# A change to a kernel

A Trainium2 kernel in Tile for eight cores. Each change is traced through the code before it is run; then its result is given, and at the end why.

## The inputs

From the reference program:

~~~python
D_MODEL = 2048
BATCH = 1
SEQ = 256
DEPTH = 2
N_A_LAYERS = DEPTH // 2
N_B_LAYERS = DEPTH - N_A_LAYERS
BLK = 128
ROPE_THETA = 500000.0
NORM_EPS = 1e-6
A_HEAD_DIM = 128
A_HEADS = D_MODEL // A_HEAD_DIM
A_ROT_DIM = A_HEAD_DIM // 4
A_GROUPS = ((128, 1), (512, 4), (2048, 16))
N_A_GROUPS = len(A_GROUPS)
A_GROUP_WIDTH = A_HEADS * A_HEAD_DIM
B_HEADS = D_MODEL // 128
B_NOPE_DIM = 128
B_ROPE_DIM = 64
B_V_DIM = 128
B_Q_LORA = 512
B_KV_LORA = 512
FFN_HIDDEN = -(-(8 * D_MODEL) // (3 * 256)) * 256
kernel_name = 'yoco_dilated_mla_hybrid'
_drawn_inputs = setup_float32
def setup_float32(seed: int = 0) -> dict:
    key = jax.random.key(0)
    ks = jax.random.split(key, 16)
    def w(k, shape, fan_in):
        return jax.random.normal(k, shape, jnp.float32) * fan_in ** -0.5
    def gain(k, shape):
        return 1.0 + 0.02 * jax.random.normal(k, shape, jnp.float32)
    a_cols = N_A_GROUPS * 3 * A_GROUP_WIDTH
    return {
        'x': jax.random.normal(ks[0], (BATCH, SEQ, D_MODEL), jnp.float32),
        'attn_norm_g': gain(ks[1], (DEPTH, D_MODEL)),
        'ffn_norm_g': gain(ks[2], (DEPTH, D_MODEL)),
        'a_w_qkv': w(ks[3], (N_A_LAYERS, D_MODEL, a_cols), D_MODEL),
        'a_w_o': w(ks[4], (N_A_LAYERS, A_GROUP_WIDTH, D_MODEL), A_GROUP_WIDTH),
        'kv_norm_g': gain(ks[5], (D_MODEL,)),
        'b_w_kv_a': w(ks[6], (D_MODEL, B_KV_LORA + B_ROPE_DIM), D_MODEL),
        'b_kv_a_norm_g': gain(ks[7], (B_KV_LORA,)),
        'b_w_kv_b': w(ks[8], (B_KV_LORA, B_HEADS * (B_NOPE_DIM + B_V_DIM)), B_KV_LORA),
        'b_w_q_a': w(ks[9], (N_B_LAYERS, D_MODEL, B_Q_LORA), D_MODEL),
        'b_q_a_norm_g': gain(ks[10], (N_B_LAYERS, B_Q_LORA)),
        'b_w_q_b': w(ks[11], (N_B_LAYERS, B_Q_LORA, B_HEADS * (B_NOPE_DIM + B_ROPE_DIM)), B_Q_LORA),
        'b_w_o': w(ks[12], (N_B_LAYERS, B_HEADS * B_V_DIM, D_MODEL), B_HEADS * B_V_DIM),
        'ffn_w_gu': w(ks[13], (DEPTH, D_MODEL, 2 * FFN_HIDDEN), D_MODEL),
        'ffn_w_down': w(ks[14], (DEPTH, FFN_HIDDEN, D_MODEL), FFN_HIDDEN),
        'final_norm_g': gain(ks[15], (D_MODEL,)),
    }
def setup_float32(seed=0):
    import zlib
    import numpy as np
    out = dict(_drawn_inputs(seed))
    spreads = {}
    factors = {'attn_norm_g': 6.712,
     'ffn_norm_g': 2.72,
     'kv_norm_g': 8.0,
     'b_kv_a_norm_g': 8.0,
     'b_q_a_norm_g': 8.0,
     'final_norm_g': 2.747}
    for name, (base, spread) in spreads.items():
        noise = np.random.default_rng([zlib.crc32(name.encode()), seed]).standard_normal(out[name].shape)
        drawn = base * np.exp(spread * noise) if base else spread * noise
        out[name] = __import__('jax').numpy.asarray(drawn.astype(out[name].dtype))
    for name, factor in factors.items():
        out[name] = (out[name] * factor).astype(out[name].dtype)
    return out
def setup_inputs():
    return {k: jnp.asarray(v).astype(jnp.bfloat16) for k, v in setup_float32(0).items()}
~~~

## The kernel

This version passes the check below. Parts that the changes do not touch are left out, as marked.

~~~python
import ml_dtypes
import numpy as np
import concourse.bass as bass
from concourse import mybir
ALL = ("core_a", "core_b", "hbm")
DT = mybir.dt
F32, F32R, BF16, FP16, U16 = DT.float32, DT.float32r, DT.bfloat16, DT.float16, DT.uint16
ACTF = mybir.ActivationFunctionType
ALU = mybir.AluOpType
AX = mybir.AxisListType
EPS = 1e-6
D = 2048
HID = 704
NEG = -1e30
# ... lines 15 to 29 left out
def _tables():
# ... lines 31 to 40 left out
    rope = np.concatenate([ropea, ropeb], 1).reshape(2, 128, 192).transpose(1, 0, 2)
    q = np.arange(256)[:, None]
    k = np.arange(256)[None, :]
    ms = [(k <= q) & (q - k <= 128), (k <= q) & ((q - k) % 4 == 0), (k <= q) & ((q - k) % 16 == 0)]
    ms = [np.where(m, 0.0, NEG).astype(np.float32) for m in ms]
# ... lines 46 to 48 left out
    masks = np.concatenate([m0, m1], 1)
    return np.ascontiguousarray(rope), np.ascontiguousarray(masks).astype(ml_dtypes.bfloat16)
def kernel(tc, ins, outs):
    nc = tc.nc
    out = outs[0]
    V, S, G, T = nc.vector, nc.scalar, nc.gpsimd, nc.tensor
    pid = nc.sync.partition_id()
    pidv = nc.vector.partition_id()
    rope_np, mask_np = _tables()
    rope_d = nc.inline_tensor(rope_np, name="rope_c")
    mask_d = nc.inline_tensor(mask_np, name="mask_c")
    x = ins["x"]
    from contextlib import ExitStack
    ET = mybir.EngineType
    with ExitStack() as es:
        cp = es.enter_context(tc.sbuf_pool(name="const", bufs=1))
        pm = es.enter_context(tc.psum_pool(name="pm", bufs=1))
        n_ps = [0]
        def ps(shape, dtype=F32, tag="mm"):
            n_ps[0] += 1
            return pm.tile(shape, dtype, name=f"{tag}{n_ps[0]}", tag=tag, bufs=4)
        def st(shape, dtype, name, **kw):
            return cp.tile(shape, dtype, name=name, **kw)
        def k1(shape, dtype, name):
            return st(shape, dtype, name, tag="k1", bufs=6)
        def k2(shape, dtype, name):
# ... lines 75 to 81 stand in the diff
        def ring(name, uses=1):
            i = free_slots.pop(0)
            slot_of[name], refs[name] = i, uses
            return rp.tile([128, 1536], U16, name=name, offset=i * 3072)
        def used(name):
            refs[name] -= 1
            if refs[name] == 0:
                free_slots.append(slot_of[name])
                pump()
        queue = []
        arr = {}
        dma = [1500.0]
        def pump():
            while queue and queue[0][0]():
                queue.pop(0)[1]()
# ... lines 97 to 101 left out
        clock = [0.0]
# ... lines 103 to 146 left out
        def pe(cols):
            return ("pe", cols * 0.513)
        def w(ns):
            return ("w", ns)
        def rel(tag, n=1):
            live[tag] -= n
        recvP = [st([128, 8 * 258], U16, f"recvP{t}") for t in range(2)]
        recvQ = [st([128, 8 * 258], U16, f"recvQ{t}") for t in range(2)]
        def rview(tile, w_):
            return tile[:, : 8 * w_].rearrange("p (r f) -> p r f", r=8)
        loads = []
        def ld(out_, in_, limit=None, key=None):
            n = 2
            for d in out_.shape:
                n *= d
            dma[0] = max(dma[0], clock[0] + 1500) + n / 330.0
            if key is not None:
                arr[key] = dma[0]
            i = nc.sync.dma_start(out=out_, in_=in_)
            if limit is not None and len(loads) >= limit:
# ... lines 167 to 172 stand in the diff
        identf = st([128, 128], F32, "identf")
        G.memset(identf[:], 0.0)
        G.affine_select(out=identf[:], in_=identf[:], compare_op=ALU.not_equal, fill=1.0, base=0, pattern=[[-1, 128]], channel_multiplier=1)
        identb = st([128, 128], BF16, "identb")
        V.tensor_copy(identb[:], identf[:])
        identh = st([128, 128], FP16, "identh")
        V.tensor_copy(identh[:], identf[:])
        mhalf = st([128, 2], F32, "mhalf")
        V.memset(mhalf[:], -0.5)
        onesb = st([128, 1], BF16, "onesb")
        V.memset(onesb[:], 1.0)
        grow = st([32, 128], BF16, "grow")
        nc.scalar.dma_start(out=grow[0:16, :], in_=ins["attn_norm_g"][0, :].rearrange("(c p) -> c p", p=128))
        xb = [recvQ[t][:, 0:D].bitcast(BF16) for t in range(2)]
        junk = [recvP[t][:, 0:D].bitcast(BF16) for t in range(2)]
        ld(xb[0][:, 0:1024], x[0, 0:128, 0:1024])
        ld(xb[0][:, 1024:2048], x[0, 0:128, 1024:2048])
        gf = st([128, 32], F32, "gf")
        G_FFN, G_KV, G_C, G_A1 = 16, 20, 22, 30
        wq = ins["a_w_qkv"][0].rearrange("(k p) (j c) -> p k j c", p=128, j=9)
        wst, wr = {}, {}
        wst_live = [0]
        def load_qkv(g, k):
            if k % 2 == 0:
                wst[g, k] = wst[g, k + 1] = ring(f"wst{g}_{k // 2}", 2)
                wst_live[0] += 1
            w_ = wst[g, k][:, (k % 2) * 768:(k % 2 + 1) * 768].bitcast(BF16)
            ld(w_.rearrange("p (j c) -> p j c", j=3), wq[:, k, g * 3:g * 3 + 3, bass.ds(pid * 256, 256)], key=("w", g, k))
        for k in range(4):
# ... lines 202 to 220 stand in the diff
        wo_src = [ins[n][0].rearrange("(h p) c -> p h c", p=128) for n in ("a_w_o", "b_w_o")]
        gu_src = [ins["ffn_w_gu"][l].rearrange("(k p) (j c) -> p k j c", p=128, j=2) for l in range(2)]
        def load_wo(l, q):
            n = 6 if q < 2 else 4
            w_ = ring(f"wo{l}{q}", 2)[:, 0:n * 256].bitcast(BF16).rearrange("p (h c) -> p h c", h=n)
            ld(w_, wo_src[l][:, 6 * q:6 * q + n, :], LIM, key=("wo", l, q))
            wo[l].append(w_)
        def load_gu(l, k):
            w_ = ring(f"gu{l}_{k}", 2)[:, 0:2 * HID].bitcast(BF16).rearrange("p (j c) -> p j c", j=2)
            ld(w_, gu_src[l][:, k, :, bass.ds(pid * HID, HID)], LIM, key=("gu", l, k))
            gu[l].append(w_)
# ... lines 232 to 241 stand in the diff
            return dn[l][n * 2 + j // 3][:kk, j % 3, :]
        xr_t = [ring(f"xr{i}") for i in range(6)]
        def xr(c, t):
            v = xr_t[c // 3][:].bitcast(F32R).rearrange("p (a b) -> p a b", a=3)
# ... lines 246 to 262 stand in the diff
            V.tensor_scalar_add(ss[:], ss[:], EPS)
            G.tensor_tensor(out=rstdx[t][:], in0=ss[:], in1=mhalf[:, 0:1], op=ALU.pow)
            V.tensor_scalar_mul(rstdxs[t][:], rstdx[t][:], SCALE_A)
        hT = [[st([128, 2, 128], F32, f"h{l}T{t}") for t in range(2)] for l in range(2)]
        gsel = st([128, 1], F32, "gsel")
# ... lines 268 to 273 stand in the diff
        def late_consts():
            p = ps([128, 32], BF16, "c")
            T.transpose(p[:], grow[:], identb[0:32, 0:32])
            V.tensor_copy(gf[:, 16:32], p[:, 16:32])
            V.tensor_copy(gsel[:], gf[:, bass.ds(pidv + G_C, 1)])
            yield "ld", ("xo",)
            for t in range(2):
                yield "c", 1
                p = ps([128, 2, 128], BF16, "c")
                for b in range(2):
                    T.transpose(p[:, b, :], xo[:, t, b * 128:(b + 1) * 128], identb[:])
                V.tensor_copy(hT[0][t][:], p[:])
                rel("c")
                yield pe(256)
            arr["h0",] = clock[0]
        qT, kT, vA = {}, {}, {}
        for g in range(3):
            kT[g] = k2([128, 2, 256], F32, f"kT{g}")
            for t in range(2):
                qT[g, t] = k1([128, 2, 128], F32, f"qT{g}{t}")
                vA[g, t] = h5([128, 256], FP16, f"vA{g}{t}")
        def rope_apply(src, nh, hd, cosw, sinw, tmpname, dst, eng=None):
            e = eng or V
            h = hd // 2
            t1 = st([128, nh, hd], F32, tmpname + "a", tag=tmpname + "a", bufs=2)
            t2 = st([128, nh, hd], F32, tmpname + "b", tag=tmpname + "b", bufs=2)
            e.tensor_mul(t1[:], src, cosw.unsqueeze(1).to_broadcast([128, nh, hd]))
            e.tensor_mul(t2[:, :, 0:h], src[:, :, h:hd], sinw[:, 0:h].unsqueeze(1).to_broadcast([128, nh, h]))
# ... lines 302 to 312 stand in the diff
                w_ = wst[g, k][:, (k % 2) * 768:(k % 2 + 1) * 768].bitcast(BF16)
                e = (0, 1, 0, 2)[k % 4]
                if e == 2:
                    G.tensor_copy(r, w_)
                elif e == 1:
                    S.activation(out=r, in_=w_, func=ACTF.Copy)
                else:
                    V.tensor_copy(r, w_)
                wr[g, k] = r
                if k % 2 == 1:
                    wst_live[0] -= 1
                used(f"wst{g}_{k // 2}")
        def qkv_mm(g, k, t, pq, pv):
            r = wr[g, k]
            T.matmul(pq[:], lhsT=xr(k, t), rhs=r[:, 0:512], start=k == 0, stop=k == 15)
            T.matmul(pv[:], lhsT=xr(k, t), rhs=r[:, 512:768], start=k == 0, stop=k == 15)
# ... lines 329 to 335 stand in the diff
        def qkv_out(g, t, pq, pv):
            qk = k2([128, 4, 128], F32, f"qk{g}{t}")
            S.activation(out=qk[:, 0:2, :], in_=pq[:, 0:256].rearrange("p (a b) -> p a b", a=2), func=ACTF.Copy, scale=rstdxs[t][:])
            V.tensor_scalar_mul(qk[:, 2:4, :], pq[:, 256:512].rearrange("p (a b) -> p a b", a=2), rstdx[t][:])
            S.activation(out=vA[g, t][:], in_=pv[:], func=ACTF.Copy, scale=rstdx[t][:])
            rel("mm", 2)
            rope_apply(qk[:, :, 0:32], 4, 32, rope[:, t, 0:32], rope[:, t, 32:64], "ropa", qk[:, :, 0:32])
            yield w(2000)
            yield "c", 1
            p = ps([128, 4, 128], F32, "c")
            for j in range(4):
                T.transpose(p[:, j, :], qk[:, j, :], identf[:])
            S.copy(qT[g, t][:], p[:, 0:2, :])
            V.tensor_copy(kT[g][:, :, t * 128:(t + 1) * 128], p[:, 2:4, :])
            rel("c")
            yield pe(1024)
            if t == 0:
                if g == 0:
                    yield "c", 2
                    for h in range(2):
                        scA[h] = ps([128, 512], F32, "c")
                        T.matmul(scA[h][:, 0:384], lhsT=identb[:], rhs=masks[:, 0:384], start=True, stop=False)
# ... lines 358 to 365 left out
        def gather(dst, src, w_):
# ... lines 367 to 369 left out
            cc.remote_dma_broadcast_einops(rview(dst, w_), src, remote_sem=sem, repeat="R p f -> S p R f")
            cc.wait_inc(sem, 16, acquire=[dst[:]])
        def alltoall(dst, src, w_):
# ... lines 373 to 375 left out
            cc.remote_dma_broadcast_einops(rview(dst, w_), src, remote_sem=sem, rearrange="R p S f -> S p R f")
            cc.wait_inc(sem, 16, acquire=[dst[:]])
        XW = 2600
        def softmax(scs, n, name):
            nm = st([128, 2], F32, name + "m", tag="nm", bufs=4)
            for i, (sc, _) in enumerate(scs):
# ... lines 382 to 385 left out
            pr = st([128, 768], FP16, name + "p", tag="prob", bufs=2)
            l = st([128, 2], F32, name + "l", tag="l", bufs=4)
            o = 0
            for i, (sc, wd) in enumerate(scs):
                S.activation(out=pr[:, o:o + wd], in_=sc, func=ACTF.Exp, bias=m, scale=1.0, accum_out=l[:, i:i + 1])
                o += wd
            return pr, l
        def softmax2(pr, l, n, parts, name):
            if parts == 2:
                V.tensor_tensor(out=l[:, 0:1], in0=l[:, 0:1], in1=l[:, 1:2], op=ALU.add)
            rl = st([128, 1], F32, name + "r", tag="rl", bufs=4)
            V.reciprocal(rl[:], l[:, 0:1])
# ... lines 398 to 404 stand in the diff
            pT = st([128, 6, 128], FP16, name, tag="pT", bufs=2)
            if cp_:
                V.tensor_copy(pT[:, :nb, :], pt[:, :nb, :])
            else:
                S.copy(pT[:, :nb, :], pt[:, :nb, :])
            return pT
        def attnA0():
            sm = [softmax([(scA[h][:, 0:384], 384)], 384, f"A0{h}") for h in range(2)]
# ... lines 413 to 436 stand in the diff
                sa, sb = ps([128, 512], F32, "c"), ps([128, 256], F32, "c")
                T.matmul(sa[:], lhsT=identb[:], rhs=masks[:, 512:1024], start=True, stop=False)
                T.matmul(sb[:], lhsT=identb[:], rhs=masks[:, 1024:1280], start=True, stop=False)
                yield pe(768)
                for g in range(3):
                    o = sa[:, g * 256:(g + 1) * 256] if g < 2 else sb[:]
                    T.matmul(o, lhsT=qT[g, 1][:, h, :], rhs=kT[g][:, h, :], start=False, stop=g >= 1)
                    yield pe(1024)
                sm = softmax([(sa[:], 512), (sb[:], 256)], 768, f"A1{h}")
# ... lines 446 to 475 stand in the diff
                    T.matmul(pb, lhsT=wo[l][hd // 6][:, hd % 6, b * 128:(b + 1) * 128], rhs=rv[:, hd // 2, (hd % 2) * 128:(hd % 2 + 1) * 128], start=hd == 0, stop=hd == 15)
# ... lines 477 to 492 stand in the diff
            s = st([128, 1], F32, name + "s", tag="rs_s", bufs=4)
            V.reduce_sum(out=s[:], in_=rv.bitcast(F32).rearrange("p r f -> p (r f)"), axis=AX.X)
            return s
        ISPLIT = ((0, 384), (384, 704))
        def ffn(l, t, src, dst):
            yield "prio", 1
            rv = rview(src, 258)
            s = part_sum(rv[:, :, 256:258], f"f{l}{t}")
            r = st([128, 4], F32, f"fr{l}{t}", tag="fr", bufs=4)
            G.tensor_tensor(out=r[:, 0:1], in0=s[:], in1=mhalf[:, 0:1], op=ALU.pow)
            act = k2([128, HID], FP16, f"act{l}{t}")
            aT = k2([128, 6, 128], FP16, f"aT{l}{t}")
            part = st([128, 8, 256], U16, f"part{l}{t}", tag=f"part{t}", bufs=1)
# ... lines 506 to 518 stand in the diff
                pg, pu = ps([128, 512]), ps([128, 512])
                for k in range(16):
                    lhsT = rv[:, k // 2, (k % 2) * 128:(k % 2 + 1) * 128].bitcast(FP16)
                    yield "ld", ("gu", l, k)
                    w_ = gu[l][k]
                    T.matmul(pg[:, :n], lhsT=lhsT, rhs=w_[:, 0, c0:c1], start=k == 0, stop=k == 15)
                    T.matmul(pu[:, :n], lhsT=lhsT, rhs=w_[:, 1, c0:c1], start=k == 0, stop=k == 15)
                    if i == 1:
                        used(f"gu{l}_{k}")
                    yield pe(2 * n)
                    if i == 0 and k == 3:
                        V.tensor_scalar_mul(r[:, 1:2], r[:, 0:1], 0.5)
                        V.tensor_tensor(out=r[:, 2:3], in0=r[:, 0:1], in1=r[:, 1:2], op=ALU.mult)
                    if i == 1 and k == 6:
                        yield "c", 1
                        transp(0, 3)
                        rel("c")
                        yield pe(384)
                th = k2([128, 384], F32, f"th{l}{t}{i}")
                S.activation(out=th[:, :n], in_=pg[:, :n], func=ACTF.Tanh, scale=r[:, 1:2])
                V.scalar_tensor_tensor(out=th[:, :n], in0=th[:, :n], scalar=1.0, in1=pg[:, :n], op0=ALU.add, op1=ALU.mult)
                V.scalar_tensor_tensor(out=act[:, c0:c1], in0=th[:, :n], scalar=r[:, 2:3], in1=pu[:, :n], op0=ALU.mult, op1=ALU.mult)
                rel("mm", 2)
            def evac(n, p):
                o = part[:, 2 * n:2 * n + 2, :].bitcast(FP16)
                pv_ = p[:].rearrange("p (a b) -> p a b", a=2)
                if n == 3:
                    S.copy(o[:, 0:1, :], pv_[:, 0:1, :])
                    V.tensor_copy(o[:, 1:2, :], pv_[:, 1:2, :])
                elif n % 2 == 0:
                    S.copy(o, pv_)
                else:
                    V.tensor_copy(o, pv_)
                rel("mm")
            def dmm(p, n, j0, j1):
# ... lines 554 to 560 stand in the diff
                    yield pe(512)
            yield "mm", 2
            pn_ = [ps([128, 512]) for _ in range(2)]
# ... lines 564 to 567 left out
            rel("c")
            yield pe(384)
            yield "mm", 1
            p2 = ps([128, 512])
            yield from dmm(p2, 2, 0, 3)
# ... lines 573 to 575 left out
            yield from dmm(p2, 2, 3, 6)
            evac(2, p2)
            yield "mm", 1
            p3 = ps([128, 512])
# ... lines 580 to 587 left out
        def b_latent(t, src):
            rv = rview(src, 256).bitcast(FP16)
            h = k1([128, 2, 128], F32, f"h2T{t}")
            lat["h2", t] = h
# ... lines 592 to 621 stand in the diff
            S.copy(pay[:, :, 128:136].bitcast(FP16), p[:, 320:384].rearrange("p (a b) -> p a b", a=8))
            V.tensor_scalar_add(pay[:, :, 136:138].bitcast(F32), p[:, 256:257].unsqueeze(1).to_broadcast([128, 8, 1]), EPS / 8)
# ... lines 624 to 654 stand in the diff
            V.tensor_tensor(out=rh[:, 2:3], in0=rh[:, 0:1], in1=rh[:, 0:1], op=ALU.mult)
            yield w(XW)
        kTB = st([128, 2, 256], FP16, "kTB")
        kpT = st([64, 256], FP16, "kpT")
        vB, qTB, qpT = {}, {}, {}
        def b_qkv(t):
            rv = rview(recvP[t], 138)
            rh = rstdh[t]
            sc = st([128, 2], F32, f"bsc{t}", tag="bsc", bufs=2)
            V.reduce_sum(out=sc[:], in_=rv[:, :, 136:138].bitcast(F32).rearrange("p (a r) f -> p a (r f)", a=2), axis=AX.X)
            V.tensor_scalar(out=sc[:], in0=sc[:], scalar1=rh[:, 2:3], scalar2=EPS, op0=ALU.mult, op1=ALU.add)
            G.tensor_tensor(out=sc[:], in0=sc[:], in1=mhalf[:], op=ALU.pow)
            V.tensor_tensor(out=sc[:], in0=sc[:], in1=rh[:, 0:2], op=ALU.mult)
            kpf = st([128, 1, 64], F32, f"kpf{t}", tag="kpf", bufs=2)
            G.tensor_copy(kpf[:, 0, :].rearrange("p (a b) -> p a b", a=8), rv[:, :, 128:136].bitcast(FP16))
            kp = st([128, 1, 64], FP16, f"kp{t}", tag="kp", bufs=2)
            rope_apply(kpf[:], 1, 64, rope[:, t, 64:128], rope[:, t, 128:192], "ropk", kp[:], eng=G)
            yield "ld", ("qb",)
            yield "c", 2
            pkv, pq = ps([128, 512], F32, "c"), ps([128, 512], F32, "c")
            for r in range(4):
                T.matmul(pq[:, 0:384], lhsT=rv[:, 4 + r, 0:128].bitcast(FP16), rhs=small["qb"][:, r, :], start=r == 0, stop=r == 3)
# ... lines 677 to 708 left out
            S.copy(kTB[:, :, t * 128:(t + 1) * 128], p[:, 2:4, :])
            S.copy(kpT[:, t * 128:(t + 1) * 128], p[:64, 6, :])
            V.tensor_copy(qTB[t][:], p[:, 0:2, :])
            V.tensor_copy(qpT[t][:], p[:64, 4:6, :])
            rel("c")
            yield pe(256)
            yield w(800)
        def attnB(t):
            so = st([128, 256], U16, f"soB{t}", tag=f"so{t}", bufs=1)
            n = 128 * (t + 1)
            yield "c", 2
            pns, scs, sms = [], [], []
            mk = masks[:, 384:512] if t == 0 else masks[:, 512 + 768:512 + 1024]
            for h in range(2):
                sc = ps([128, 512], F32, "c")
                T.matmul(sc[:, :n], lhsT=identb[:], rhs=mk, start=True, stop=False)
                T.matmul(sc[:, :n], lhsT=qTB[t][:, h, :], rhs=kTB[:, h, :n], start=False, stop=False)
                T.matmul(sc[:, :n], lhsT=qpT[t][:, h, :], rhs=kpT[:, :n], start=False, stop=True)
                yield pe(3 * n)
                sms.append(softmax([(sc[:, :n], n)], n, f"B{t}{h}"))
            rel("c", 2)
# ... lines 730 to 757 stand in the diff
                T.matmul(p[:], lhsT=identh[:], rhs=rv[:, r, :], start=False, stop=r == 7)
            yield pe(2560)
            pay = st([128, 258], U16, f"pay9{t}", tag=f"payh{t}", bufs=1)
            ss = st([128, 1], F32, f"ssf{t}", tag="ssf", bufs=2)
            jk = h5([128, 256], BF16, f"jk{t}")
            S.activation(out=jk[:], in_=p[:], func=ACTF.Square, scale=D ** -0.5, accum_out=ss[:])
            V.tensor_tensor(out=pay[:, 0:256].bitcast(FP16), in0=p[:], in1=gfin[:], op=ALU.mult)
            V.tensor_scalar_add(pay[:, 256:258].bitcast(F32), ss[:], EPS / 8)
            rel("c")
            yield w(900)
            gather(recvP[t], pay[:], 258)
            yield w(XW)
            rv = rview(recvP[t], 258)
            s = part_sum(rv[:, :, 256:258], f"fo{t}")
            r = st([128, 1], F32, f"for{t}", tag="for", bufs=2)
            G.tensor_tensor(out=r[:], in0=s[:], in1=mhalf[:, 0:1], op=ALU.pow)
            ob = st([128, 8, 256], BF16, f"ob{t}", tag=f"part{t}", bufs=1)
            V.tensor_scalar_mul(ob[:, 0:5, :], rv[:, 0:5, 0:256].bitcast(FP16), r[:])
            S.activation(out=ob[:, 5:8, :], in_=rv[:, 5:8, 0:256].bitcast(FP16), func=ACTF.Copy, scale=r[:])
            nc.sync.dma_start(out=out[0, t * 128:(t + 1) * 128, 0:1280], in_=ob[:, 0:5, :].rearrange("p a b -> p (a b)"))
            nc.scalar.dma_start(out=out[0, t * 128:(t + 1) * 128, 1280:2048], in_=ob[:, 5:8, :].rearrange("p a b -> p (a b)"))
        def program(t):
# ... lines 780 to 786 left out
            yield from out_proj(0, t, recvP[t], hT[0][t], hT[1][t], G_FFN, recvQ[t])
# ... lines 788 to 796 left out
        def qkv_stream():
            yield "prio", 1
            yield w(3000)
# ... lines 800 to 817 stand in the diff
                    x_stats(0)
                if k == 12:
# ... lines 820 to 826 stand in the diff
            spawn(late_consts(), 3)
            for g in range(1, 3):
# ... lines 829 to 835 stand in the diff
                yield "mm", 2
                a = ps([128, 512]), ps([128, 256])
                for k in range(16):
                    yield from qkv_step(g, k, 1, a)
                spawn(qkv_out(g, 1, *a), 1)
            for i in range(6):
                used(f"xr{i}")
        small = {}
        def load_small(name, n, src, b):
            small[name] = ring(name, 1 if name.endswith("_") else 2)[:, 0:n].bitcast(BF16).rearrange("p (b c) -> p b c", b=b)
            ld(small[name], src.rearrange("(b p) c -> p b c", p=128), LIM, key=(name,))
        def can_wst(k):
            return lambda: free_slots and (k % 2 == 1 or wst_live[0] < 5)
        def can_w():
            return len(free_slots) > 48 - conv_i[0]
        def qpush(f, *a):
            queue.append((can_w, lambda: f(*a)))
# ... lines 853 to 858 stand in the diff
            qpush(load_wo, 0, q)
        for k in range(16):
            qpush(load_gu, 0, k)
# ... lines 862 to 864 left out
        qpush(load_small, "kva_", 1152, ins["b_w_kv_a"][:, :], 2)
        qpush(load_small, "qa_", 1024, ins["b_w_q_a"][0], 2)
        def prescale():
            small["kva"] = kva = ring("kva", 2)[:, 0:1152].bitcast(FP16).rearrange("p (b c) -> p b c", b=2)
            small["qa"] = qa = ring("qa", 2)[:, 0:1024].bitcast(FP16).rearrange("p (b c) -> p b c", b=2)
            spawn(prescale_run(kva, qa), -1)
        def prescale_run(kva, qa):
# ... lines 872 to 879 stand in the diff
        queue.append((lambda: len(free_slots) >= 2 and ("qa_",) in arr, prescale))
        qpush(load_small, "kvb0", 1024, ins["b_w_kv_b"][0:256, :], 2)
        qpush(load_small, "kvb1", 1024, ins["b_w_kv_b"][256:512, :], 2)
        qpush(load_small, "qb", 1536, ins["b_w_q_b"][0], 4)
# ... lines 884 to 895 left out
~~~

## The check

Each version is built for the chip and then run in the instruction-level simulator with its race detector on. The run must end, and the outputs must be finite and agree with the reference within bounds. A version can fail by a data race, a semaphore race, a deadlock, NaN or inf, wrong values, a read of memory that it has not written, or a refusal by the build. The simulator fills memory that was never written with NaN and refuses most reads of bytes that still belong to an earlier tile. Tile gives a tile its slot at its first write; tiles of one tag take their slots in the order in which the code first writes them, while other ready work may be reordered; a deadlock over slots is found when the kernel is built.

## Change 1, to the kernel above

~~~diff
--- before.py
+++ after.py
@@ -75,7 +75,7 @@
             return st(shape, dtype, name, tag="k2", bufs=6)
         def h5(shape, dtype, name):
             return st(shape, dtype, name, tag="h5", bufs=8)
-        NRING = 40
+        NRING = 41
         rp = es.enter_context(tc.sbuf_pool(name="ring", bufs=1))
         free_slots = list(range(NRING))
         refs, slot_of = {}, {}
@@ -167,6 +167,13 @@
                 tc.add_manual_dep(i.ins, loads[-limit].ins.name, mybir.DependencyInfo(mybir.DependencyClass.Sync, mybir.DependencyReason.DATA), reason="bounded queue")
             loads.append(i)
         es.enter_context(tc.manual_schedule(engines={ET.PE, ET.Activation, ET.DVE, ET.Pool, ET.SP}))
+        wz = st([128, 256], BF16, "wz")
+        V.memset(wz[:], 0.0)
+        def warm_pe(n):
+            p = ps([128, 512], F32, "c")
+            for _ in range(n):
+                T.matmul(p[:, 0:256], lhsT=wz[:, 0:128], rhs=wz[:], start=True, stop=True)
+        warm_pe(12)
         warm = st([128, 1], F32, "warm")
         V.memset(warm[:], 0.0)
         S.activation(out=warm[:], in_=warm[:], func=ACTF.Exp)
@@ -202,19 +209,14 @@
             load_qkv(0, k)
         for c in range(2):
             ld(xb[1][:, c * 1024:(c + 1) * 1024], x[0, 128:256, c * 1024:(c + 1) * 1024])
-        nc.scalar.dma_start(out=grow[16:18, :], in_=ins["ffn_norm_g"][0, :].rearrange("(c p) -> c p", p=128))
-        nc.scalar.dma_start(out=grow[18:20, :], in_=ins["ffn_norm_g"][1, :].rearrange("(c p) -> c p", p=128))
-        nc.scalar.dma_start(out=grow[20:22, :], in_=ins["kv_norm_g"][:].rearrange("(c p) -> c p", p=128))
-        nc.scalar.dma_start(out=grow[22:26, :], in_=ins["b_kv_a_norm_g"][:].rearrange("(c p) -> c p", p=128))
-        nc.scalar.dma_start(out=grow[26:30, :], in_=ins["b_q_a_norm_g"][0, :].rearrange("(c p) -> c p", p=128))
-        nc.sync.dma_start(out=grow[30:32, :], in_=ins["attn_norm_g"][1, bass.ds(pid * 256, 256)].rearrange("(c p) -> c p", p=128))
         for k in range(4, 10):
             load_qkv(0, k)
         rope = st([128, 2, 192], F32, "rope")
-        ld(rope[:], rope_d[:, :, :])
         masks = st([128, 512 + 1024], BF16, "masks")
-        ld(masks[:], mask_d[:, :])
-        LIM = 4
+        def table_loads():
+            ld(rope[:], rope_d[:, :, :], key=("tab",))
+            ld(masks[:], mask_d[:, :])
+        LIM = 3
         wo = [[], []]
         gu = [[], []]
         dn = [[], []]
@@ -232,10 +234,10 @@
         def load_dn(l, n, a):
             src = ins["ffn_w_down"][l]
             w_ = ring(f"dn{l}{n}{a}", 2)[:].bitcast(BF16).rearrange("p (j c) -> p j c", j=3)
-            m = 3 - a
+            m = 3 - 2 * a
             ld(w_[:, 0:m, :], src[a * 384:a * 384 + m * 128, n * 512:(n + 1) * 512].rearrange("(j p) c -> p j c", p=128), LIM)
             if a == 1:
-                ld(w_[:64, 2, :], src[640:704, n * 512:(n + 1) * 512], LIM)
+                ld(w_[:96, 1:3, :], src[512:704, n * 512:(n + 1) * 512].rearrange("(j p) c -> p j c", p=96), LIM)
             arr["dn", l, n, a] = dma[0]
             dn[l].append(w_)
         def dnw(l, j, n, kk):
@@ -246,17 +248,19 @@
             return v[:, c % 3, t * 128:(t + 1) * 128]
         rstdx = [st([128, 1], F32, f"rstdx{t}") for t in range(2)]
         rstdxs = [st([128, 1], F32, f"rstdxs{t}") for t in range(2)]
-        def x_transpose(t):
-            for c4 in range(4):
-                p = ps([128, 4, 128], BF16, "c")
-                for c in range(4):
-                    T.transpose(p[:, c, :], xb[t][:, (c4 * 4 + c) * 128:(c4 * 4 + c + 1) * 128], identb[:])
-                for c in range(4):
-                    cc_ = c4 * 4 + c
-                    if c % 2 == 0:
+        def x_transpose(t, tiles):
+            for i in tiles:
+                n = 3 if i < 5 else 1
+                p = ps([128, 3, 128], BF16, "c")
+                for c in range(n):
+                    T.transpose(p[:, c, :], xb[t][:, (i * 3 + c) * 128:(i * 3 + c + 1) * 128], identb[:])
+                if i % 2 == 0:
+                    o = xr_t[i][:].bitcast(F32R).rearrange("p (a b) -> p a b", a=3)[:, 0:n, t * 128:(t + 1) * 128]
+                    V.tensor_tensor(out=o, in0=p[:, 0:n, :], in1=gf[:, 3 * i:3 * i + n].unsqueeze(2).to_broadcast([128, n, 128]), op=ALU.mult)
+                else:
+                    for c in range(n):
+                        cc_ = i * 3 + c
                         S.activation(out=xr(cc_, t), in_=p[:, c, :], func=ACTF.Copy, scale=gf[:, cc_:cc_ + 1])
-                    else:
-                        V.tensor_scalar_mul(xr(cc_, t), p[:, c, :], gf[:, cc_:cc_ + 1])
         def x_stats(t):
             ss = st([128, 1], F32, f"ssx{t}")
             S.activation(out=junk[t], in_=xb[t], func=ACTF.Square, scale=D ** -0.5, accum_out=ss[:])
@@ -268,6 +272,12 @@
         xo = st([128, 2, 256], BF16, "xo")
         gfin = st([128, 256], BF16, "gfin")
         def late_loads():
+            nc.sync.dma_start(out=grow[16:18, :], in_=ins["ffn_norm_g"][0, :].rearrange("(c p) -> c p", p=128))
+            nc.sync.dma_start(out=grow[18:20, :], in_=ins["ffn_norm_g"][1, :].rearrange("(c p) -> c p", p=128))
+            nc.sync.dma_start(out=grow[20:22, :], in_=ins["kv_norm_g"][:].rearrange("(c p) -> c p", p=128))
+            nc.sync.dma_start(out=grow[22:26, :], in_=ins["b_kv_a_norm_g"][:].rearrange("(c p) -> c p", p=128))
+            nc.sync.dma_start(out=grow[26:30, :], in_=ins["b_q_a_norm_g"][0, :].rearrange("(c p) -> c p", p=128))
+            nc.sync.dma_start(out=grow[30:32, :], in_=ins["attn_norm_g"][1, bass.ds(pid * 256, 256)].rearrange("(c p) -> c p", p=128))
             for t in range(2):
                 ld(xo[:, t, :], x[0, t * 128:(t + 1) * 128, bass.ds(pid * 256, 256)], key=("xo",))
             ld(gfin[:], ins["final_norm_g"][:].partition_broadcast(128))
@@ -302,11 +312,11 @@
             e.tensor_mul(t2[:, :, h:hd], src[:, :, 0:h], sinw[:, h:hd].unsqueeze(1).to_broadcast([128, nh, h]))
             e.tensor_add(dst, t1[:], t2[:])
         conv_i = [0]
-        def convert_to(i):
+        def convert_to(i, force=0):
             while conv_i[0] < min(i, 48):
                 n = conv_i[0]
                 g, k = n // 16, n % 16
-                if not free_slots or (g, k) not in wst:
+                if n >= force and (not free_slots or (g, k) not in wst or arr["w", g, k] > clock[0] + 300):
                     return
                 conv_i[0] += 1
                 r = ring(f"wr{g}_{k}", 2)[:, :].bitcast(F32R)
@@ -329,7 +339,7 @@
             used(f"wr{g}_{k}")
         def qkv_step(g, k, t, ab):
             yield "ld", ("w", g, k)
-            convert_to(g * 16 + k + 1)
+            convert_to(g * 16 + k + 1, g * 16 + k + 1)
             qkv_mm(g, k, t, *ab)
             yield pe(768)
         scA = {}
@@ -398,7 +408,7 @@
             pn = st([128, 768], FP16, name + "n", tag="pn", bufs=2)
             V.tensor_scalar_mul(pn[:, :n], pr[:, :n], rl[:])
             return pn
-        def tpv(pn, nb, name, po, h, vf, cp_):
+        def tpv(pn, nb, name, cp_):
             pt = ps([128, 6, 128], FP16, "c")
             for b in range(nb):
                 T.transpose(pt[:, b, :], pn[:, b * 128:(b + 1) * 128], identh[:])
@@ -413,24 +423,24 @@
             rel("c", 2)
             pn = [softmax2(*sm[h], 384, 1, f"A0{h}") for h in range(2)]
             yield w(2400)
-            yield "c", 3
-            po = ps([128, 2, 128], F32, "c")
+            yield "c", 2
             so = st([128, 256], U16, "soA0", tag="so0", bufs=1)
-            pT = [tpv(pn[h], 3, f"pTA0{h}", po, h, None, h == 0) for h in range(2)]
+            pT = [tpv(pn[h], 3, f"pTA0{h}", h == 0) for h in range(2)]
             yield pe(768)
             rel("c", 2)
-            yield w(700)
+            yield w(400)
+            yield "c", 2
+            po = [ps([128, 128], F32, "c") for _ in range(2)]
             for h in range(2):
                 for b in range(3):
-                    T.matmul(po[:, h, :], lhsT=vA[b, 0][:, h * 128:(h + 1) * 128], rhs=pT[h][:, b, :], start=b == 0, stop=b == 2)
-                (S.copy if h == 0 else V.tensor_copy)(so[:, h * 128:(h + 1) * 128].bitcast(FP16), po[:, h, :])
+                    T.matmul(po[h][:], lhsT=vA[b, 0][:, h * 128:(h + 1) * 128], rhs=pT[h][:, b, :], start=b == 0, stop=b == 2)
+                (S.copy if h == 0 else V.tensor_copy)(so[:, h * 128:(h + 1) * 128].bitcast(FP16), po[h][:])
             yield pe(768)
-            rel("c")
-            yield w(500)
+            rel("c", 2)
+            yield w(300)
             gather(recvP[0], so[:], 256)
             yield w(XW + 2000)
         def attnA1():
-            po = None
             so = st([128, 256], U16, "soA1", tag="so1", bufs=1)
             for h in range(2):
                 yield "c", 2
@@ -446,30 +456,29 @@
                 rel("c", 2)
                 pn = softmax2(*sm, 768, 2, f"A1{h}")
                 yield w(3300)
-                if po is None:
-                    yield "c", 1
-                    po = ps([128, 2, 128], F32, "c")
                 yield "c", 1
-                pT = tpv(pn, 6, f"pTA1{h}", po, h, None, True)
+                pT = tpv(pn, 6, f"pTA1{h}", True)
                 rel("c")
                 yield pe(768)
-                yield w(800)
+                yield w(600)
+                yield "c", 1
+                po = ps([128, 128], F32, "c")
                 for b in range(6):
-                    T.matmul(po[:, h, :], lhsT=vA[b // 2, b % 2][:, h * 128:(h + 1) * 128], rhs=pT[:, b, :], start=b == 0, stop=b == 5)
-                (S.copy if h == 0 else V.tensor_copy)(so[:, h * 128:(h + 1) * 128].bitcast(FP16), po[:, h, :])
+                    T.matmul(po[:], lhsT=vA[b // 2, b % 2][:, h * 128:(h + 1) * 128], rhs=pT[:, b, :], start=b == 0, stop=b == 5)
+                (S.copy if h == 0 else V.tensor_copy)(so[:, h * 128:(h + 1) * 128].bitcast(FP16), po[:])
+                rel("c")
                 yield pe(768)
-            rel("c")
-            yield w(500)
+            yield w(300)
             gather(recvP[1], so[:], 256)
             yield w(XW + 2000)
         def out_proj(l, t, src, hin, hout, gcol, dst):
             rv = rview(src, 256).bitcast(FP16)
-            yield "c", 1
-            p = ps([128, 512], F32, "c")
+            yield "c", 2
+            pp = [ps([128, 256], F32, "c") for _ in range(2)]
             pay = st([128, 258], U16, f"payh{l}{t}", tag=f"payh{t}", bufs=1)
-            sq = st([128, 2, 128], BF16, f"sqh{l}{t}", tag="sq", bufs=2)
+            sq = [st([128, 128], BF16, f"sqh{l}{t}{b}", tag="sq", bufs=4) for b in range(2)]
             for b in range(2):
-                pb = p[:, b * 128:(b + 1) * 128]
+                pb = pp[b][:, 0:128]
                 for hd in range(16):
                     if b == 0 and hd % 6 == 0:
                         yield "ld", ("wo", l, hd // 6)
@@ -477,16 +486,17 @@
                     if hd % 4 == 3:
                         yield pe(512)
                 V.tensor_add(hout[:, b, :], pb, hin[:, b, :])
-                S.activation(out=sq[:, b, :], in_=hout[:, b, :], func=ACTF.Square, scale=D ** -0.5)
+                S.activation(out=sq[b][:], in_=hout[:, b, :], func=ACTF.Square, scale=D ** -0.5)
                 V.tensor_scalar_mul(pay[:, b * 128:(b + 1) * 128].bitcast(FP16), hout[:, b, :], gf[:, gcol + b:gcol + b + 1])
             for q in range(3):
                 used(f"wo{l}{q}")
-            yield w(1000)
+            yield w(300)
+            ms = pp[0][:, 128:129]
             for b in range(2):
-                T.matmul(p[:, 256:257], lhsT=sq[:, b, :], rhs=onesb[:], start=b == 0, stop=b == 1)
-            V.tensor_scalar_add(pay[:, 256:258].bitcast(F32), p[:, 256:257], EPS / 8)
-            rel("c")
-            yield w(400)
+                T.matmul(ms, lhsT=sq[b][:], rhs=onesb[:], start=b == 0, stop=b == 1)
+            V.tensor_scalar_add(pay[:, 256:258].bitcast(F32), ms, EPS / 8)
+            rel("c", 2)
+            yield w(300)
             gather(dst, pay[:], 258)
             yield w(XW)
         def part_sum(rv, name):
@@ -506,13 +516,13 @@
             def transp(j0, j1):
                 pt = ps([128, 3, 128], FP16, "c")
                 for j in range(j0, j1):
-                    n = 128 if j < 5 else 64
-                    T.transpose(pt[:n, j - j0, :], act[:, j * 128:j * 128 + n], identh[:])
+                    c, n = (j * 128, 128) if j < 4 else (512 + (j - 4) * 96, 96)
+                    T.transpose(pt[:n, j - j0, :], act[:, c:c + n], identh[:])
                 if j1 == 6:
-                    S.copy(aT[:, j0:5, :], pt[:, 0:5 - j0, :])
-                    V.tensor_copy(aT[:64, 5, :], pt[:64, 2, :])
+                    S.copy(aT[:, 3, :], pt[:, 0, :])
+                    S.copy(aT[:96, 4:6, :], pt[:96, 1:3, :])
                 else:
-                    S.copy(aT[:, j0:j1, :], pt[:, 0:j1 - j0, :])
+                    S.copy(aT[:, 0:3, :], pt[:, 0:3, :])
             for i, (c0, c1) in enumerate(ISPLIT):
                 n = c1 - c0
                 yield "mm", 2
@@ -554,7 +564,7 @@
                 for j in range(j0, j1):
                     if j % 3 == 0:
                         yield "ld", ("dn", l, n, j // 3)
-                    kk = 128 if j < 5 else 64
+                    kk = 128 if j < 4 else 96
                     T.matmul(p[:], lhsT=aT[:kk, j, :], rhs=dnw(l, j, n, kk), start=j == 0, stop=j == 5)
                     if j % 3 == 2:
                         used(f"dn{l}{n}{j // 3}")
@@ -592,30 +602,31 @@
             yield "ld", ("pre",)
             kva, qa = small["kva"], small["qa"]
             h16 = h5([128, 2, 128], FP16, f"h16{t}")
-            sq = st([128, 2, 128], BF16, f"sqb{t}", tag="sq", bufs=2)
-            yield "c", 1
-            p = ps([128, 512], F32, "c")
+            sq = [st([128, 128], BF16, f"sqb{t}{b}", tag="sq", bufs=4) for b in range(2)]
+            yield "c", 2
+            pp = [ps([128, 128], F32, "c") for _ in range(2)]
             for b in range(2):
-                pb = p[:, b * 128:(b + 1) * 128]
+                pb = pp[b][:]
                 for r in range(8):
                     T.matmul(pb, lhsT=rv[:, r, b * 128:(b + 1) * 128], rhs=identh[:], start=r == 0, stop=r == 7)
                 yield pe(1024)
                 V.tensor_add(h16[:, b, :], pb, hT[1][t][:, b, :])
-                V.tensor_add(h[:, b, :], pb, hT[1][t][:, b, :])
-                S.activation(out=sq[:, b, :], in_=h[:, b, :], func=ACTF.Square, scale=D ** -0.5)
-            yield "c", 2
-            p1, p2 = ps([128, 512], F32, "c"), ps([128, 512], F32, "c")
-            yield w(450)
+            for b in range(2):
+                V.tensor_add(h[:, b, :], pp[b][:], hT[1][t][:, b, :])
+                S.activation(out=sq[b][:], in_=h[:, b, :], func=ACTF.Square, scale=D ** -0.5)
+            rel("c", 2)
+            yield w(400)
+            yield "c", 3
+            p1, p2, p = ps([128, 512], F32, "c"), ps([128, 512], F32, "c"), ps([128, 512], F32, "c")
             for b in range(2):
                 T.matmul(p1[:], lhsT=h16[:, b, :], rhs=kva[:, b, 0:512], start=b == 0, stop=b == 1)
-                yield pe(512)
             for b in range(2):
                 T.matmul(p2[:], lhsT=h16[:, b, :], rhs=qa[:, b, :], start=b == 0, stop=b == 1)
-                yield pe(512)
             for b in range(2):
                 T.matmul(p[:, 320:384], lhsT=h16[:, b, :], rhs=kva[:, b, 512:576], start=b == 0, stop=b == 1)
             for b in range(2):
-                T.matmul(p[:, 256:257], lhsT=sq[:, b, :], rhs=onesb[:], start=b == 0, stop=b == 1)
+                T.matmul(p[:, 256:257], lhsT=sq[b][:], rhs=onesb[:], start=b == 0, stop=b == 1)
+            yield pe(2200)
             pay = st([128, 8, 138], U16, f"pay4{t}", tag=f"pay4{t}", bufs=1)
             S.copy(pay[:, 0:4, 0:128].bitcast(FP16), p1[:].rearrange("p (a b) -> p a b", a=4))
             V.tensor_copy(pay[:, 4:8, 0:128].bitcast(FP16), p2[:].rearrange("p (a b) -> p a b", a=4))
@@ -624,31 +635,30 @@
             rel("c", 3)
             used("kva")
             used("qa")
-            yield w(1000)
+            yield w(700)
             alltoall(recvQ[t], pay[:], 138)
             yield w(XW)
         def b_sum(t):
             rv = rview(recvQ[t], 138)
-            yield "c", 1
-            p = ps([128, 512], F32, "c")
+            yield "c", 2
+            p, p2 = ps([128, 128], F32, "c"), ps([128, 64], F32, "c")
             for r in range(8):
-                T.matmul(p[:, 0:128], lhsT=rv[:, r, 0:128].bitcast(FP16), rhs=identh[:], start=r == 0, stop=r == 7)
+                T.matmul(p[:], lhsT=rv[:, r, 0:128].bitcast(FP16), rhs=identh[:], start=r == 0, stop=r == 7)
             pay = st([128, 138], U16, f"pay5{t}", tag=f"pay5{t}", bufs=1)
             sq = st([128, 128], BF16, f"sqc{t}", tag="sqc", bufs=2)
-            S.activation(out=sq[:], in_=p[:, 0:128], func=ACTF.Square, scale=512.0 ** -0.5)
+            S.activation(out=sq[:], in_=p[:], func=ACTF.Square, scale=512.0 ** -0.5)
             s = part_sum(rv[:, :, 136:138], f"bs{t}")
             rh = rstdh[t]
             G.tensor_tensor(out=rh[:, 0:1], in0=s[:], in1=mhalf[:, 0:1], op=ALU.pow)
-            V.tensor_scalar_mul(pay[:, 0:128].bitcast(FP16), p[:, 0:128], gsel[:])
-            yield pe(1024)
+            V.tensor_scalar_mul(pay[:, 0:128].bitcast(FP16), p[:], gsel[:])
             for r in range(8):
-                T.matmul(p[:, 128:136], lhsT=identh[:], rhs=rv[:, r, 128:136].bitcast(FP16), start=r == 0, stop=r == 7)
-            V.tensor_scalar_mul(pay[:, 128:136].bitcast(FP16), p[:, 128:136], rh[:, 0:1])
-            yield pe(400)
-            yield w(300)
-            T.matmul(p[:, 256:257], lhsT=sq[:], rhs=onesb[:], start=True, stop=True)
-            V.tensor_copy(pay[:, 136:138].bitcast(F32), p[:, 256:257])
-            rel("c")
+                T.matmul(p2[:, 0:8], lhsT=identh[:], rhs=rv[:, r, 128:136].bitcast(FP16), start=r == 0, stop=r == 7)
+            yield pe(1300)
+            yield w(200)
+            T.matmul(p2[:, 16:17], lhsT=sq[:], rhs=onesb[:], start=True, stop=True)
+            V.tensor_copy(pay[:, 136:138].bitcast(F32), p2[:, 16:17])
+            V.tensor_scalar_mul(pay[:, 128:136].bitcast(FP16), p2[:, 0:8], rh[:, 0:1])
+            rel("c", 2)
             yield w(400)
             gather(recvP[t], pay[:], 138)
             V.tensor_scalar_mul(rh[:, 1:2], rh[:, 0:1], SCALE_B)
@@ -730,28 +740,33 @@
             pns = [softmax2(*sms[h], n, 1, f"B{t}{h}") for h in range(2)]
             yield w(1700)
             yield "c", 2
-            po = ps([128, 2, 128], F32, "c")
-            pt = ps([128, 4, 128], FP16, "c")
             pT = st([128, 6, 128], FP16, f"pTB{t}", tag="pT", bufs=2)
             for h in range(2):
+                pt = ps([128, 2, 128], FP16, "c")
                 for b in range(t + 1):
-                    T.transpose(pt[:, h * 2 + b, :], pns[h][:, b * 128:(b + 1) * 128], identh[:])
-                (V.tensor_copy if h == 0 else S.copy)(pT[:, h * 2:h * 2 + t + 1, :], pt[:, h * 2:h * 2 + t + 1, :])
-            yield pe(256 * (t + 1))
-            yield w(500)
-            for h in range(2):
-                for b in range(t + 1):
-                    T.matmul(po[:, h, :], lhsT=vB[b][:, h, :], rhs=pT[:, h * 2 + b, :], start=b == 0, stop=b == t)
-                (S.copy if h == 0 else V.tensor_copy)(so[:, h * 128:(h + 1) * 128].bitcast(FP16), po[:, h, :])
+                    T.transpose(pt[:, b, :], pns[h][:, b * 128:(b + 1) * 128], identh[:])
+                (V.tensor_copy if h == 0 else S.copy)(pT[:, h * 2:h * 2 + t + 1, :], pt[:, 0:t + 1, :])
             yield pe(256 * (t + 1))
             rel("c", 2)
-            yield w(400)
+            yield w(300)
+            yield "c", 2
+            for h in range(2):
+                po = ps([128, 128], F32, "c")
+                for b in range(t + 1):
+                    T.matmul(po[:], lhsT=vB[b][:, h, :], rhs=pT[:, h * 2 + b, :], start=b == 0, stop=b == t)
+                (S.copy if h == 0 else V.tensor_copy)(so[:, h * 128:(h + 1) * 128].bitcast(FP16), po[:])
+            yield pe(256 * (t + 1))
+            rel("c", 2)
+            yield w(300)
             gather(recvQ[t], so[:], 256)
             yield w(XW)
         def final(t):
             yield "c", 1
             rv = rview(recvQ[t], 256).bitcast(FP16)
             p = ps([128, 256], F32, "c")
+            if t == 1:
+                for _ in range(10):
+                    T.matmul(p[:, 0:256], lhsT=wz[:, 0:128], rhs=wz[:], start=True, stop=True)
             for b in range(2):
                 T.matmul(p[:, b * 128:(b + 1) * 128], lhsT=lat["h3", t][:, b, :], rhs=identf[:], start=b == 0, stop=False)
             for r in range(8):
@@ -800,18 +815,22 @@
             p = ps([128, 16], BF16, "c")
             T.transpose(p[:], grow[0:16, :], identb[0:16, 0:16])
             V.tensor_copy(gf[:, 0:16], p[:])
-            x_transpose(0)
-            yield w(1500)
+            x_transpose(0, (0, 1))
+            convert_to(2, 2)
+            x_transpose(0, (2, 3))
+            convert_to(4, 4)
+            x_transpose(0, (4, 5))
+            yield w(1800)
             yield "mm", 2
             a = ps([128, 512]), ps([128, 256])
             for k in range(4):
                 yield from qkv_step(0, k, 0, a)
-            x_transpose(1)
+            x_transpose(1, range(6))
             yield pe(2048)
             yield "mm", 2
             b = ps([128, 512]), ps([128, 256])
             for k in range(4, 16):
-                convert_to(k + 3)
+                convert_to(k + 6)
                 yield from qkv_step(0, k, 0, a)
                 yield from qkv_step(0, k - 4, 1, b)
                 if k == 8:
@@ -820,7 +839,7 @@
                     x_stats(1)
             spawn(qkv_out(0, 0, *a), 0)
             for k in range(12, 16):
-                convert_to(k + 6)
+                convert_to(k + 8)
                 yield from qkv_step(0, k, 1, b)
             spawn(qkv_out(0, 1, *b), 1)
             ccs[0] = es.enter_context(tc.collective(replica_groups=[list(range(8))], shared_outs=[r[:] for r in recvP + recvQ], sems=18))
@@ -829,7 +848,7 @@
                 yield "mm", 2
                 a = ps([128, 512]), ps([128, 256])
                 for k in range(16):
-                    convert_to(g * 16 + k + 4)
+                    convert_to(g * 16 + k + 7)
                     yield from qkv_step(g, k, 0, a)
                 spawn(qkv_out(g, 0, *a), 0)
             for g in range(1, 3):
@@ -853,6 +872,8 @@
         for g in range(3):
             for k in range(0 if g else 10, 16):
                 queue.append((can_wst(k), lambda g=g, k=k: load_qkv(g, k)))
+            if g == 0:
+                queue.append((lambda: True, table_loads))
             if g == 1:
                 queue.append((lambda: True, late_loads))
         for q in range(3):
@@ -872,8 +893,10 @@
             yield "prio", -1
             yield "ld", ("qa_",)
             for b in range(2):
-                G.tensor_scalar(out=kva[:, b, :], in0=small["kva_"][:, b, :], scalar1=gf[:, G_KV + b:G_KV + b + 1], scalar2=None, op0=ALU.mult)
-                G.tensor_scalar(out=qa[:, b, :], in0=small["qa_"][:, b, :], scalar1=gf[:, G_A1 + b:G_A1 + b + 1], scalar2=None, op0=ALU.mult)
+                V.tensor_scalar_mul(kva[:, b, :], small["kva_"][:, b, :], gf[:, G_KV + b:G_KV + b + 1])
+                yield w(1000)
+                V.tensor_scalar_mul(qa[:, b, :], small["qa_"][:, b, :], gf[:, G_A1 + b:G_A1 + b + 1])
+                yield w(1000)
             used("kva_")
             used("qa_")
             arr["pre",] = clock[0]
~~~

### Trace

1. Hunks in order:
- `NRING` goes from 40 to 41, 3072 more bytes per partition.
- New `wz`, and `warm_pe(12)`, whose PSUM tile uses tag "c".
- The six `grow[16:32]` loads move into `late_loads`. The `rope` and `masks` loads move into a queued `table_loads`. `LIM` goes from 4 to 3.
- `load_dn`, `transp` and `dmm` split the last 320 hidden rows 128+96+96.
- `x_transpose` works on three-column tiles. `convert_to` gains `force`.
- `tpv` loses parameters. `attnA0`, `attnA1`, `out_proj`, `b_latent` and `attnB` use one PSUM tile per half, `b_sum` uses two tiles, `p` and `p2`, and tag "sq" gets four slots.
- `final(1)` gets ten zero matmuls. `qkv_stream` converts earlier. `prescale_run` moves from G to V.

2. `warm_pe`: `V.memset(wz[:], 0.0)` writes all 256 columns before the matmuls read them. The output is 256 fp32, 1 KiB, inside one bank. Nobody reads `p`, and each matmul has start=True. The tile takes one of four "c" slots and is released after its last write.

3. Space: the ring becomes 41*3072 = 125952 bytes, and `wz` adds 512. "sq" goes from 2*512 to 4*256 bytes, unchanged. Growth is 3584 bytes. Several const tiles are in left-out lines, so the total cannot be formed; a tight limit stays a residual risk.

4. `x_transpose`: for i=0..4 n=3, for i=5 n=1, so columns 0..15 are each covered once. The view of `xr_t[i]` is 1536*2/4 = 768 = 3*256, and `xr(15, t)` lies in `xr_t[5]`. The V instruction has one PSUM input and `gf` from SBUF, which stays within the one-PSUM-input rule in the Trainium skill's PSUM page. `gf[:, 0:16]` is written just before.

5. `convert_to(2, 2)`: wst entries k=0..9 exist before the stream runs. Slots at that point: 6 xr + 5 wst = 11 of 41, so `ring` has 30 left. In `qkv_step`, `yield "ld", ("w", g, k)` precedes the forced conversion, so wst and `arr` are present. The new `arr["w", g, k]` lookup is reached only after the `not in wst` test, and `load_qkv` sets both.

6. Are `rope` and `masks` written before use? `table_loads` follows g0 k=15 in the queue. Five pairs are live at the start, so pair 7 loads once three pairs have been converted, which the forced step at k=5 guarantees. The first reader, `qkv_out(0,0)`, is spawned after k=15, so the loads are traced first.

7. Is `grow[16:32]` written before `late_consts` runs `T.transpose(p[:], grow[:], ...)`? Its wait `yield "ld", ("xo",)` comes after that transpose. `late_loads` follows g1 k=15 in the queue; that pair needs 11 converted pairs, conv_i = 22. Forced conversion reaches 22 only at g1 k=5. Before the spawn, `convert_to(k + 8)` at k=15 allows 23, subject to `arr <= clock + 300`.

8. The estimated clock, at 596 ns per weight load:
- g0 k=3 arrives near 5470, k=9 near 10635, k=15 near 14210. The tables end near 15700. g1 k=5 arrives near 19280, so its unforced conversion needs a clock near 18980.
- The stream does k=4 near 7660, then 788 ns per k, reaching k=15's end near 17100. Four more t=1 steps bring it to about 18700 when it executes `spawn(late_consts(), 3)`.
So at the spawn itself `late_loads` may be a few hundred ns away.

9. Does `late_consts` start at the spawn? The scheduler lines are left out. The printed numbers (0 and 1 for `qkv_out`, 3 for `late_consts`, "prio" 1 for the stream) read as priorities in which 3 goes last. On that reading it starts when the stream is blocked. g1 arrivals trail consumption only from about k=12, and the g1 "mm" pair is free because `qkv_out(0,0)` has released two. By k=5 conv_i is at least 22 and the loads are traced. Should the first segment run at spawn, or the stream stall just there, rows 16..31 would be unwritten. This stays open and is the main risk.

10. Down projection: a=0 loads rows 0..383; a=1 loads 384..511 into j=0, then 512..703 as 2*96 into `w_[:96, 1:3]`. `transp(3, 6)` takes act columns 384..511, 512..607 and 608..703. `aT[:96, 4:6]` matches `kk = 96` for j=4,5. No unwritten partition is read.

11. Attention: in `attnA0` both `tpv` tiles are released before `yield "c", 2` for the two `po`. `attnA1` takes and returns one tile at each stage. `attnB` takes two `pt`, then two `po`. No "c" is held while more are requested here, so the printed counts give no hold-and-wait cycle. All printed `tpv` calls use the new signature.

12. `out_proj`: `ms = pp[0][:, 128:129]` opens with start=True in the bank holding `pb` for b=0. By the PSUM page this clears bits, not data, and that group had stopped and been read. In `b_sum`, columns 0:8 of `p2` are finished before 16:17 starts, and the later read still finds its data. `b_latent` finishes reading `pp` before `rel("c", 2)`.

13. "sq": each t stream holds at most two tiles between the Square and its matmul, so two streams need four slots. The count fits.

14. `final(1)`: zero matmuls set bits on columns 0:256. The b=0 `identf` matmul then has start=True and clears the whole bank, so b=1 with start=False overwrites. The sums are unaffected.

15. `prescale_run` on V: bf16 SBUF in, fp16 SBUF out, fp32 pointer scalar, all legal. `gf` is read only after "qa_" arrives, behind the wo and gu loads. `used` still follows both halves.

16. Weighing: every fully printed path closes. The riskiest new access is the `grow[:]` transpose in `late_consts`; forced conversion at g1 k=5 closes it if priority 3 defers the start. If not, NaN-filled bytes are read. A pass is the likelier forecast, with that read as the leading alternative.

Verdict before the run: it passes the check (chance of passing: 66 in 100).

### Result

The version produced NaN or inf.

~~~text
concourse.bass_interp.WorkerFailure: Worker process crashed during simulation: 1 (exit code 1), 2 (exit code 1), 3 (exit code 1), 4 (exit code 1), 5 (exit code 1), 6 (exit code 1), 7 (exit code 1), 8 (exit code 1)
Worker 1 raised bass_rust.NonfiniteError: c19_444 has 2048 nan elements, 100%
(The other workers' errors are in this exception's `raised`, and on stderr.)
~~~

## Trying a fix

Step 9's open case: tile c19, the first "c" tile after `b`, is the `p` of `late_consts`. Its 2048 NaN elements are 128 partitions times columns 16 to 31, read by `V.tensor_copy(gf[:, 16:32], p[:, 16:32])`. The repair must wait for `late_loads` and count the tile.

~~~diff
--- before.py
+++ after.py
@@ -283,9 +283,11 @@
             ld(gfin[:], ins["final_norm_g"][:].partition_broadcast(128))
         def late_consts():
+            yield "ld", ("xo",)
+            yield "c", 1
             p = ps([128, 32], BF16, "c")
             T.transpose(p[:], grow[:], identb[0:32, 0:32])
             V.tensor_copy(gf[:, 16:32], p[:, 16:32])
             V.tensor_copy(gsel[:], gf[:, bass.ds(pidv + G_C, 1)])
-            yield "ld", ("xo",)
+            rel("c")
             for t in range(2):
                 yield "c", 1
@@ -893,4 +895,5 @@
             yield "prio", -1
             yield "ld", ("qa_",)
+            yield "ld", ("h0",)
             for b in range(2):
                 V.tensor_scalar_mul(kva[:, b, :], small["kva_"][:, b, :], gf[:, G_KV + b:G_KV + b + 1])
~~~

The key ("xo",) is set inside `late_loads` after all six `grow` loads are traced, so the transpose then follows them. The tile is now counted against the four "c" slots and given back. `prescale_run` waits for ("h0",), so `gf` is written first. Risks are the later start of `late_consts`, whose left-out readers likely wait for the same key, and value faults in the 96-row split that the NaN hid. Both look small. Chance of passing: 82 in 100.

The patched version passed the check.

The run confirms that the patch cures the fault; the patched version was not run on a chip. Two parts are not proven alone. The cause's "count the tile" is not a must: before the change the same tile was taken uncounted and passed. The ("h0",) wait holds `prescale_run` past the `hT[0]` transposes, more order than `gf` needs. What left-out readers wait for is a guess.

## Why change 1 failed

The deciding rule is Tile's: it orders accesses to the same bytes as the code issues them, so a load issued later cannot feed an earlier read. Before the change the `grow` loads stood in straight-line code ahead of the spawn, so the late wait in `late_consts` did no harm.

On a chip the failing version would also be harmed (not run): `gf[:, 16:32]` and `gsel`, the gains for the FFN, KV and latent norms and for the second layer's attention norm, would come from stale SBUF bytes, and no printed line rewrites them.

The trace in hindsight. Step 7 found the exact place: the wait `yield "ld", ("xo",)` comes after the transpose. Step 8 then put the 22nd conversion at a clock near 18980 against a spawn near 18700, which already pointed to a read before the loads.

Step 9 went wrong. It named a start at the spawn as an open risk, but preferred to read the 3 in `spawn(late_consts(), 3)` as deferring the start past g1 k=5, and step 16 let "forced conversion at g1 k=5" count as the closing line. Forced conversion makes the loads get issued; it makes `late_consts` wait for nothing. A priority was being used in place of a dependency. The name c19 in the message settles the timing, although the scheduler lines are left out: had the g1 pair `a` been taken first, it would have used numbers 19 and 20, so `late_consts` ran its first segment before that pair was taken.

Step 8's arrivals are also only lower bounds, because `ld` uses `max(dma[0], clock[0] + 1500)` and a late callback pushes them later.

Step 11 has a slip that plays no part in the failure: the score stage of `attnA1` takes and returns two "c" tiles, `sa` and `sb`, not one.

To carry over. When loads move from straight-line code into a queued callback, check that every reader can issue its first read only after those loads are issued, for instance because it waits on a key set after them or is spawned after them; a spawn priority or a clock estimate does not ensure that.
